# A change to a kernel

A Trainium2 kernel in Tile. Each change is traced through the code before it is run; then its result is given, and at the end why.

## The inputs

From the reference program:

~~~python
D_MODEL = 1024
BATCH = 1
SEQ = 256
DEPTH = 2
D_FF = 2816
CHUNK = 128
A_GROUPS = 4
A_GROUP_CH = 128
A_HALF = A_GROUPS * A_GROUP_CH
N_HEADS = 8
HEAD_DIM = 64
ATT_W = N_HEADS * HEAD_DIM
IDX_HEADS = 8
IDX_DIM = 64
TOPK_MAX = 256
Q_BLOCK = 128
ROPE_THETA = 10000.0
EPS = 1e-6
SPLIT_SIZES = (A_HALF, A_HALF, ATT_W, ATT_W, ATT_W, IDX_HEADS * IDX_DIM, IDX_DIM, IDX_HEADS, D_MODEL, D_MODEL)
SPLIT_POINTS = tuple(int(v) for v in np.cumsum(SPLIT_SIZES)[:-1])
N_IN = int(sum(SPLIT_SIZES))
CTX_LEN = 256
GRID_W = 64
N_MOD = 6
MLP_HIDDEN = 4 * D_MODEL
CONV_CH = D_MODEL // 2
CONV_W = 31
DIFF_HEADS = 4
DIFF_DQK = 64
DIFF_DV = 2 * DIFF_DQK
ROPE_BASE = 10000.0
EV_QK = DIFF_HEADS * 2 * DIFF_DQK
EV_VW = DIFF_HEADS * DIFF_DV
EV_Q0 = 2 * CONV_CH
EV_K0 = EV_Q0 + EV_QK
EV_V0 = EV_K0 + EV_QK
EVEN_IN = EV_V0 + EV_VW
EVEN_MIX = CONV_CH + EV_VW
HY_CH = D_MODEL // 2
HY_ORDER = 2
HY_SHORT_W = 3
HY_EMB = 33
HY_FFN = 64
HY_FAST = 0.3
HY_SLOW = 1.5
HY_TARGET = 1e-2
def setup_inputs(seed=0):
    out = dict(first_inputs(seed))
    for name, value in second_inputs(seed + 1).items():
        if name != "x":
            out[name + "_2"] = value
    return out
def setup_inputs(seed=0):
    import zlib
    import numpy as np
    out = dict(_drawn_inputs(seed))
    spreads = {}
    factors = {'b_gate': 8.0,
     'gmlp_ln_g': 5.067,
     'gmlp_ln_b': 8.0,
     'norm1_g_2': 3.652,
     'ev_conv_b_2': 8.0,
     'ev_ln_g_2': 7.392,
     'ev_ln_b_2': 8.0,
     'ev_lq1_2': 6.914,
     'ev_lk1_2': 8.0,
     'ev_lq2_2': 8.0,
     'ev_lk2_2': 8.0,
     'ev_subln_g_2': 6.493,
     'od_hy_short_b_2': 8.0,
     'od_hy_b1_2': 8.0,
     'od_hy_freq1_2': 8.0,
     'od_hy_b2_2': 8.0,
     'od_hy_freq2_2': 8.0,
     'od_dn_alog_f_2': 8.0,
     'od_dn_dtb_f_2': 7.927,
     'od_dn_dtb_b_2': 3.701,
     'od_dn_norm_g_2': 7.498}
    for name, (base, spread) in spreads.items():
        noise = np.random.default_rng([zlib.crc32(name.encode()), seed]).standard_normal(out[name].shape)
        drawn = base * np.exp(spread * noise) if base else spread * noise
        out[name] = jnp.asarray(drawn.astype(out[name].dtype))
    for name, factor in factors.items():
        out[name] = (out[name] * factor).astype(out[name].dtype)
    return out
~~~

## The kernel

This version passes the check below. Parts that the changes do not touch are left out, as marked.

~~~python
import math
from contextlib import ExitStack
import numpy as np
import concourse.bass as bass
from concourse import mybir
F32 = mybir.dt.float32
F32R = mybir.dt.float32r
AF = mybir.ActivationFunctionType
ALU = mybir.AluOpType
PSUM = bass.MemoryType.PSUM
P = 128
T = 256
D = 1024
# ... lines 14 to 22 stand in the diff
TWO_PI = (6.28125, 0.0019350051879882812, 3.019915981956753e-07)
PI_IN = 3.1415925
MLP = 4 * D
# ... lines 26 to 31 stand in the diff
    def __init__(s):
        s.parts, s.at, s.n = [], {}, 0
    def add(s, name, v):
        s.put(name, np.asarray(v).reshape(-1, P).T)
    def put(s, name, v):
        s.at[name] = (s.n, s.n + v.shape[1])
        s.parts.append(v)
        s.n += v.shape[1]
    def array(s):
        return np.ascontiguousarray(np.concatenate(s.parts, 1))
def _blocks(w, ms, ks, kmajor=False):
    order = [(m, k) for k in ks for m in ms] if kmajor else [(m, k) for m in ms for k in ks]
    return [w[k * P:(k + 1) * P, m * P:(m + 1) * P] for m, k in order]
def _pack(bl, ch=CH):
    out = np.zeros((-(-len(bl) // ch), P, ch * P), np.float32)
    for i, b in enumerate(bl):
        c, o = divmod(i, ch)
        out[c, :b.shape[0], o * P:o * P + b.shape[1]] = b
    return out
def _ffn_blocks(gu, down, parts):
    bl = []
    for hs in _parts(NFF, parts):
        for m in hs:
            bl += _blocks(gu, [m], range(KD)) + _blocks(gu, [NFF + m], range(KD))
        bl += _blocks(down, range(KD), hs)
    return bl
# ... lines 58 to 69 left out
def _ev_blocks(w_in, w_out):
    r8, r4 = range(8), range(4)
    a, g, q, k, v = np.split(w_in, 5, axis=1)
    bl = []
    for m in r4:
        bl += _blocks(a, [m], r8) + _blocks(g, [m], r8)
    bl += _blocks(k, r4, r8) + _blocks(v, r4, r8) + _blocks(q, r4, r8)
    return bl + _blocks(w_out, r8, [4, 5, 6, 7, 0, 1, 2, 3])
# ... lines 78 to 87 left out
def _mlp_blocks(w1, w2, parts):
    bl = []
    for hs in _parts(MLP // P, parts):
        bl += _blocks(w1, hs, range(KD)) + _blocks(w2, range(KD), hs)
    return bl
# ... lines 93 to 191 left out
def _prep(i):
    i = {k: np.asarray(v) for k, v in i.items()}
    a = {"xT": _tlay(i["x"][0])}
# ... lines 195 to 201 stand in the diff
        cols.add(f"b_gate{l}", i["b_gate"][l])
        a[f"gmlp_rows_{l}"] = np.stack([i["gmlp_ln_g"][l], i["gmlp_ln_b"][l], i["gmlp_b_s"][l].reshape(-1)])
# ... lines 204 to 206 left out
    a["ctxT"] = _tlay(i["ctx"][0])
    a["c2"] = np.stack([i["c"][0], i["c_ctx"]])
    for l in range(2):
        a[f"adaT_{l}"] = np.ascontiguousarray(i["ada_w"][l].T.reshape(48, P, D))
        cols.add(f"ada_b{l}", i["ada_b"][l])
# ... lines 212 to 221 stand in the diff
    a["ev_lam"] = np.stack([i[n][0] for n in ("ev_lq1", "ev_lk1", "ev_lq2", "ev_lk2")])
    bl = _od_blocks(i["od_w_in"][0], i["od_w_out"][0])
    a["w_od"], a["w_odc"] = _pack(bl, CH2), _pack(bl[:9 * KD], CH2)
    cols.put("hy_short_w", _tap_cols(i["od_hy_short_w"][0]))
    cols.add("hy_short_b", i["od_hy_short_b"][0])
    cols.add("hy_skip", i["od_hy_skip"][0])
    cols.put("dn_conv_w", _tap_cols(i["od_dn_conv_w"][0]))
# ... lines 229 to 237 left out
def weave(main, filler, ratio):
    due = 0.0
    for _ in main:
        due += ratio
        while due >= 1.0:
            due -= 1.0
            next(filler, None)
        yield
def both(a, b):
    going = [a, b]
    while going:
        for g in list(going):
            if next(g, 0) == 0:
                going.remove(g)
            else:
                yield
def drain(gen):
    for _ in gen:
        pass
class Weights:
    def __init__(s, net, ap, ntiles):
        s.net, s.ap, s.n, s.pos = net, ap, ntiles, 0
    def take(s, k=1):
        nc, wp = s.net.nc, s.net.wp
        ch = s.ap.shape[2] // P
        c, o = divmod(s.pos, ch)
        assert o + k <= ch and s.pos + k <= s.n
# ... lines 265 to 277 stand in the diff
    def __init__(s, hi, lo):
        s.hi, s.lo = hi, lo
    def put(s, nc, k, f):
        nc.scalar.copy(s.hi[:, k], f)
        nc.vector.tensor_sub(s.lo[:, k], f, s.hi[:, k].bitcast(F32))
class Norm:
    def __init__(s, net, x, g, shift=None, sfx=""):
        s.net, s.x, s.g = net, x, g
        w = T if shift is None else TS
        pool = net.cx if sfx else net.xp
        s.s = Split(pool.tile([P, KD, TS], F32R, tag="xh" + sfx, name="xh"),
                    pool.tile([P, KD, TS], F32R, tag="xl" + sfx, name="xl"))
        s.w = w
        s.acc = net.tp.tile([P, T], F32, tag="acc", name="acc", bufs=2)
        if shift is not None:
            bc = shift[:, :, None].to_broadcast([P, KD, 2])
            net.nc.scalar.copy(s.s.hi[:, :, T:], bc)
            net.nc.vector.tensor_sub(s.s.lo[:, :, T:], bc, s.s.hi[:, :, T:].bitcast(F32))
    def feed(s, k):
        n, nc = s.net, s.net.nc
        x, g = s.x[:, k], s.g[:, k:k + 1]
        hi, lo = s.s.hi[:, k, :T], s.s.lo[:, k, :T]
        nc.scalar.activation(hi, x, AF.Copy, scale=g)
        nc.vector.scalar_tensor_tensor(lo, x, g, hi.bitcast(F32), op0=ALU.mult, op1=ALU.subtract)
# ... lines 302 to 307 left out
        if k == KD - 1:
            s.finish()
    def feed_all(s):
        for k in range(KD):
            s.feed(k)
        return s
    def finish(s):
        n, nc = s.net, s.net.nc
# ... lines 316 to 319 left out
        s.R = n.tp.tile([P, T], F32, tag="R", name="R", bufs=4)
        nc.scalar.copy(s.R, n.rows(s.rt)[:, :T])
class Net:
# ... lines 323 to 329 stand in the diff
        s.mmp = st.enter_context(tc.tile_pool(name="mm", bufs=5, space=PSUM))
        s.msp = st.enter_context(tc.tile_pool(name="ms", bufs=3, space=PSUM))
        s.x = s.xp.tile([P, KD, T], F32, tag="x", name="x")
# ... lines 333 to 345 left out
        return s.tp.tile([P, w], dt, tag=tag, name=tag, **({"bufs": bufs} if bufs else {}))
# ... lines 347 to 349 left out
        return s.msp.tile([P, 512], F32, tag="ms", name="ms")
# ... lines 351 to 365 left out
    def mm3(s, ps, whi, wlo, xhi, xlo, start, stop):
        mm = s.nc.tensor.matmul
        mm(ps, whi, xhi, start=start, stop=False)
        mm(ps, whi, xlo, start=False, stop=False)
        mm(ps, wlo, xhi, start=False, stop=stop)
    def lin(s, w, sp, ks, n=T):
        ps = s.mm()
        ks = list(ks)
        for k in ks:
            hi, lo = w.take()
            s.mm3(ps[:, :n], hi, lo, sp.hi[:, k, :n], sp.lo[:, k, :n], k == ks[0], k == ks[-1])
        return ps[:, :n]
    def linc(s, w, nr):
        return s.lin(w, nr.s, range(KD), TS)
    def scaled(s, out, ps, R, func=AF.Identity, scale=1.0):
        nc = s.nc
        t = s.tmp("t")
        nc.vector.tensor_mul(t, ps[:, :T], R)
        b = s.tmp("sh", 1, bufs=6)
        nc.scalar.activation(b, ps[:, T:T + 1], AF.Copy, scale=scale)
        nc.scalar.activation(out, t, func, bias=b, scale=scale)
    def lin_tok(s, w, sp):
        pss = [s.mm(), s.mm()]
        for k in range(KD):
            hi, lo = w.take(4)
            for b in range(2):
                t = slice(b * P, (b + 1) * P)
                s.mm3(pss[b], sp.hi[:, k, t], sp.lo[:, k, t], hi, lo, k == 0, k == KD - 1)
        return pss
    def ffn(s, name, nr, nxt, parts):
        nc = s.nc
        w = Weights(s, s.a["w_" + name], 3 * NFF * KD)
        parts = _parts(NFF, parts)
        with s.tc.tile_pool(name=name, bufs=1) as pool:
            n = max(len(hs) for hs in parts)
            h = Split(pool.tile([P, n, T], F32R, name="hh"), pool.tile([P, n, T], F32R, name="hl"))
            for hs in parts:
                for m in range(len(hs)):
                    pg = s.lin(w, nr.s, range(KD))
                    pu = s.lin(w, nr.s, range(KD))
                    g = s.tmp("t")
                    nc.vector.tensor_mul(g, pg, nr.R)
                    t = s.tmp("t2")
                    nc.scalar.activation(t, g, AF.Silu)
                    f = s.tmp("t3")
                    s.last = nc.vector.tensor_mul(f, pu, t).ins
                    h.put(nc, m, f)
                    yield
                for m in range(KD):
                    ps = s.lin(w, h, range(len(hs)))
                    t = s.tmp("t2")
                    nc.vector.scalar_tensor_tensor(t, ps, 0.5, nr.R, op0=ALU.mult, op1=ALU.mult)
                    s.last = nc.vector.tensor_add(s.x[:, m], s.x[:, m], t).ins
                    if hs is parts[-1]:
                        nxt.feed(m)
                    yield
# ... lines 422 to 426 left out
    def rope(s, ps, dst, cosR, sinR, perm):
        nc = s.nc
        raw = s.tmp("t")
# ... lines 430 to 432 left out
        t1 = s.tmp("t2")
        nc.vector.tensor_mul(t1, raw, cosR)
        t2 = s.tmp("t3")
        nc.vector.tensor_mul(t2, p2[:, :T], sinR)
        nc.vector.tensor_add(dst, t1, t2)
    def mixer(s, l, nr, nxt):
        nc, tc = s.nc, s.tc
        w = Weights(s, s.a[f"w_mix_{l}"], 40 + 32 * 5 + 96 * 2 + 64)
        R, rt = nr.R, nr.rt
        with tc.tile_pool(name=f"mix{l}", bufs=1) as pool, tc.tile_pool(name=f"mixt{l}", bufs=3) as tp:
            def tile(sh, name, dt=F32, tag=None):
                return pool.tile([P] + sh, dt, name=name, tag=tag or name)
# ... lines 445 to 451 left out
            hb = tile([16], "hb")
# ... lines 453 to 457 left out
            raw = tile([T], "kiraw")
            nc.scalar.copy(raw, s.lin(w, nr.s, range(KD)))
            qi = tile([4, T], "qi")
            for m in range(4):
                s.rope(s.lin(w, nr.s, range(KD)), qi[:, m], cosR, sinR, c("perm32"))
                if m == 0:
# ... lines 464 to 469 left out
                    t2 = s.tmp("t3")
# ... lines 471 to 578 left out
            def values(h, sm):
                r0, hp = 64 * (h % 2), h // 2
                if h % 2 == 0:
                    pos[hp] = s.ms()
                po = pos[hp]
# ... lines 584 to 591 left out
                if h % 2:
                    nc.scalar.copy(o.hi[:, hp], po[:, :T])
                    nc.vector.tensor_sub(o.lo[:, hp], po[:, :T], o.hi[:, hp].bitcast(F32))
# ... lines 595 to 599 left out
            for i in range(8):
                steps.append(lambda i=i: (gate(8 + i), part_a(i)))
# ... lines 602 to 609 left out
            y = Split(tile([8, T], "yh", F32R, "kq"), tile([8, T], "yl", F32R, "ya_in"))
            for m in range(8):
                ps = s.lin(w, o, range(4))
                t = s.tmp("t2")
                nc.vector.scalar_tensor_tensor(t, th[8 + m], 1.0, ps, op0=ALU.add, op1=ALU.mult)
                nc.vector.tensor_add(t, t, th[m])
                y.put(nc, m, t)
            for m in range(KD):
                ps = s.lin(w, y, range(KD))
                s.last = nc.vector.scalar_tensor_tensor(s.x[:, m], ps, 0.5, s.x[:, m], op0=ALU.mult, op1=ALU.add).ins
                nxt.feed(m)
                yield
    def ada(s, pool):
        nc = s.nc
        cb = []
        for st in range(2):
            t = pool.tile([P, D], F32, name=f"cond{st}")
            nc.sync.dma_start(t, s.a["c2"][st].partition_broadcast(P))
            nc.scalar.activation(t, t, AF.Silu)
            cb.append(t)
# ... lines 630 to 648 left out
    def mod(s, st, l, i):
        return s.mods[st, l][:, i * 8:i * 8 + 8]
# ... lines 651 to 662 stand in the diff
                    f, f2 = s.tmp("t2"), s.tmp("t3")
                    s.scaled(f, s.linc(w, nr), nr.R, AF.Relu)
                    nc.scalar.activation(f2, f, AF.Square)
                    h.put(nc, m, f2)
                    yield
                for m in range(KD):
                    ps = s.lin(w, h, range(HP))
                    x = s.xs[st][:, m]
                    nc.vector.scalar_tensor_tensor(x, ps, s.mod(st, l, 5)[:, m:m + 1], x, op0=ALU.mult, op1=ALU.add)
                    if hs is parts[-1]:
                        nxt.feed(m)
                    yield
    def even_shared(s, pool):
# ... lines 676 to 678 left out
        lv = s.tmp("t2").rearrange("p (a b) -> p a b", a=4)
# ... lines 680 to 693 left out
    def even(s, st, nr, pool, cat):
        nc = s.nc
        w = Weights(s, s.a["w_ev"], 28 * KD)
        R, lat = nr.R, st == 0
# ... lines 698 to 710 left out
        def some(n):
            for _ in range(n):
                while convs and next(convs[0], 0) == 0:
                    convs.pop(0)
        for m in range(4):
            a, th = s.tmp("t2"), s.tmp("t3")
            s.scaled(a, s.linc(w, nr), R)
            s.scaled(th, s.linc(w, nr), R, AF.Tanh, 0.5)
# ... lines 719 to 722 left out
            y = pool.tile([P, T], F32, name=f"conv{m}")
            us.append(y)
            convs.append(taps(u, y, m))
            some(TAPS)
            yield
        def rope(dst, raw):
# ... lines 729 to 731 left out
            nc.tensor.matmul(p2[:, :T], s.ev("perm16"), raw, start=True, stop=True)
# ... lines 733 to 737 left out
        def head(dst):
            raw = s.tmp("t2") if lat else dst
# ... lines 740 to 745 left out
        for h in range(4):
            raw = s.tmp("t2")
# ... lines 748 to 785 left out
        def merge(b, po):
            ss = s.tmp("ss", 4)
            on = pool.tile([P, 4, P], F32, tag="on", name="on", bufs=1)
# ... lines 789 to 798 left out
            hi, lo = (z[:, 4:8, b * P:(b + 1) * P] for z in (cat.hi, cat.lo))
# ... lines 800 to 842 left out
        s.n2[st] = nxt = s.norm(st, 0, 1)
# ... lines 844 to 849 left out
    def hyena_filters(s, pool):
# ... lines 851 to 874 left out
        dec = c("decay").rearrange("p (b c) -> p b c", b=2)
        s.hy_rinv = s.cp.tile([P, 2, 4], F32, name="hy_rinv")
        for o in range(2):
# ... lines 878 to 900 left out
            od = [pool.tile([P, 512], F32, tag=f"fo{b}", name="fo", bufs=1) for b in range(2)]
# ... lines 902 to 912 left out
                r = pool.tile([P, 512], F32, tag="spec", name="spec", bufs=1)
# ... lines 914 to 916 left out
    def conv(s, out, src, w, taps, bias=None):
        nc = s.nc
        for j in range(taps):
            if j == 0 and bias is not None:
                nc.vector.tensor_scalar(out, src[:, :T], w[:, 0:1], bias, op0=ALU.mult, op1=ALU.add)
            elif j == 0:
                nc.vector.tensor_scalar(out, src[:, :T], w[:, 0:1], None, op0=ALU.mult)
            else:
                nc.vector.scalar_tensor_tensor(out, src[:, j:j + T], w[:, j:j + 1], out, op0=ALU.mult, op1=ALU.add)
    def padded(s, pool, ps, R, left, right):
        u = pool.tile([P, left + T + right], F32, tag="pad", name="pad", bufs=2)
        s.nc.gpsimd.memset(u[:, :left], 0.0)
        s.nc.gpsimd.memset(u[:, left + T:], 0.0)
        s.scaled(u[:, left:left + T], ps, R)
        return u
    def tok(s, rows):
        out = []
        for b in range(2):
# ... lines 935 to 937 left out
            out.append(ps)
        return out
    def delta_gates(s, pool, ps, R, sfx, rows):
        nc = s.nc
        tl = lambda n: pool.tile([P, 2, 8], F32, name=n + sfx)
        rest = s.tmp("t2")
        s.scaled(rest, ps, R)
# ... lines 945 to 948 left out
        beta, gc, egc, bk, kd, egl = (tl(n) for n in ("beta", "gc", "egc", "bk", "kd", "egl"))
# ... lines 950 to 970 left out
        for b in range(2):
            o = b * 16
            nc.tensor.matmul(pc[:, o:o + 4], s.od("trif"), z[:, b, 0:4], start=True, stop=True)
            nc.tensor.matmul(pc[:, o + 4:o + 8], s.od("trib"), z[:, b, 4:8], start=True, stop=True)
# ... lines 975 to 977 left out
        nc.vector.tensor_sub(kd, pcv[:, :, 8:16], gc)
        nc.scalar.activation(kd, kd, AF.Exp)
# ... lines 980 to 982 left out
        return dict(beta=beta, gc=gc, egc=egc, bk=bk, kd=kd, egl=egl)
    def l2tok(s, src, toks, feat, scale=1.0):
        nc = s.nc
        for b, ps in enumerate(s.tok(src)):
            ss = s.tmp("ss", 4)
            pv = ps.rearrange("p (h d) -> p h d", h=4)
            tv = toks[b]
            for h in range(4):
                nc.scalar.activation(tv[:, h], pv[:, h], AF.Square, accum_out=ss[:, h:h + 1])
            rr = s.rsqrt(ss, 1.0)
            if scale != 1.0:
                nc.vector.tensor_scalar(rr, rr, scale, None, op0=ALU.mult)
            nc.vector.tensor_tensor(tv, pv, rr[:, :, None].to_broadcast([P, 4, P]), op=ALU.mult)
            pt = s.ms()
# ... lines 997 to 1003 stand in the diff
        new = lambda tag, bufs: gp.tile([P, H, P], F32, tag=tag, name=tag, bufs=bufs)
        v4 = lambda ps: ps.rearrange("p (h c) -> p h c", h=H)
        bc = lambda v: v[:, :, None].to_broadcast([P, H, P])
        m4 = lambda m: m[:, None, :].to_broadcast([P, H, P])
        hd = lambda d: slice(4 * d, 4 * d + 4)
        at = lambda i, d: i if d == 0 else 1 - i
        dA = s.dp.tile([2, 2, H, P + 1, P], F32, name=f"dA{st}")
        dX = s.dp.tile([2, 64, 256], F32, name=f"dX{st}")
        ATs, Xs, XTs, atts, Xc = {}, {}, {}, {}, {}
        def transpose_to(dst, src):
            pt = s.ms()
            for h in range(H):
                nc.tensor.transpose(v4(pt)[:, h], src[:, h], s.c("ident"))
            nc.scalar.copy(dst, v4(pt))
            return dst
        def prep(i, d):
            b, dn = at(i, d), "fb"[d]
            blk = slice(b * P, (b + 1) * P)
            G = new("w", 3)
            nc.vector.tensor_tensor(G, m4(s.c("ident")), bc(g["gc"][:, b, hd(d)]), op=ALU.mult)
            ps = s.ms()
            mm(ps, s.c("ones"), G.rearrange("p h c -> p (h c)"), start=True, stop=True)
            pk = s.ms()
            for h in range(H):
                mm(v4(pk)[:, h], f["kT"][:, h, blk], f["kT"][:, h, blk], start=True, stop=True)
            dec = new("dec", 1)
            for h in range(H):
                nc.vector.scalar_tensor_tensor(dec[:, h], v4(ps)[:, h], g["gc"][:, b, 4 * d + h:4 * d + h + 1],
                                               s.od("big" + dn), op0=ALU.subtract, op1=ALU.max)
            nc.scalar.activation(dec, dec, AF.Exp, scale=-1.0)
            yield
            A = new("A", 2)
            for h in range(H):
                nc.vector.scalar_tensor_tensor(A[:, h], v4(pk)[:, h], g["beta"][:, b, 4 * d + h:4 * d + h + 1], dec[:, h],
                                               op0=ALU.mult, op1=ALU.mult)
            pq = None
            if o_sum is not None:
                pq = s.ms()
                for h in range(H):
# ... lines 1043 to 1052 stand in the diff
            A, X, tmp = t16("A16"), t16("X16"), t16("t16")
            base = dA[i]
            nc.sync.dma_start(A[:64], bass.AP(tensor=base.tensor, offset=base.offset,
                                              ap=[[16 * P + 16, 64], [P, 16], [1, 16]]))
            nc.gpsimd.memset(X[:64], 0.0)
            nc.gpsimd.memset(X[:64].rearrange("p i j -> p (i j)")[:, ::17], 1.0)
            yield
            for r in range(1, 16):
                nc.vector.tensor_tensor(tmp[:64, :r, :r], X[:64, :r, :r].rearrange("p j c -> p c j"),
                                        A[:64, r, None, :r].to_broadcast([64, r, r]), op=ALU.mult)
                nc.vector.tensor_reduce(X[:64, r, :r], tmp[:64, :r, :r], axis=mybir.AxisListType.X, op=ALU.add, negate=True)
# ... lines 1064 to 1075 stand in the diff
                                    Xc[i][:, hd(d), None, :].to_broadcast([P, H, 8, 16]),
                                    s.od("blk16")[:, None, :, None].to_broadcast([P, H, 8, 16]), op=ALU.mult)
            transpose_to(*((X, XT) if d else (XT, X)))
            yield
            for sz in (16, 32, 64):
                pz = s.ms()
                for h in range(H):
                    mm(v4(pz)[:, h], AT[:, h], X[:, h], start=True, stop=True)
                Z = new("w", 3)
                nc.vector.tensor_tensor(Z, v4(pz), m4(s.od(f"m{dn}{sz}")), op=ALU.mult)
                yield
                pd = s.ms()
                if sz == 64:
                    for h in range(H):
                        mm(v4(pd)[:, h], Z[:, h], XT[:, h], start=True, stop=True)
                    nc.vector.tensor_tensor(XT, XT, v4(pd), op=ALU.subtract)
                else:
                    for h in range(H):
                        mm(v4(pd)[:, h], XT[:, h], Z[:, h], start=True, stop=True)
                    nc.vector.tensor_tensor(X, X, v4(pd), op=ALU.subtract)
                    yield
                    transpose_to(XT, X)
                yield
        def state(i, d):
# ... lines 1100 to 1109 stand in the diff
                    mm(v4(pw)[:, h], kb[:, h], XT[:, h], start=True, stop=True)
                nw = new("w", 3)
                nc.scalar.activation(nw, v4(pw), AF.Copy, scale=-1.0)
                yield
            pv = s.mm()
            for h in range(H):
# ... lines 1116 to 1122 stand in the diff
                po = s.mm()
                for h in range(H):
                    mm(v4(po)[:, h], atts[i, d][:, h], vn[:, h], start=True, stop=True)
                o = v4(o_sum[:, b])
# ... lines 1127 to 1131 left out
                for h in range(H):
                    mm(v4(po)[:, h], f["qT"][:, h, blk], Sd[:, h], start=True, stop=True)
                for h in range(H):
                    nc.vector.scalar_tensor_tensor(o[:, h], v4(po)[:, h], g["egc"][:, b, 4 * d + h:4 * d + h + 1], o[:, h],
                                                   op0=ALU.mult, op1=ALU.add)
# ... lines 1137 to 1143 stand in the diff
                mm(v4(psn)[:, h], kd[:, h], vn[:, h], start=True, stop=True)
            if first:
                nc.scalar.copy(Sd, v4(psn))
            else:
                for h in range(H):
                    nc.vector.scalar_tensor_tensor(Sd[:, h], Sd[:, h], g["egl"][:, b, 4 * d + h:4 * d + h + 1], v4(psn)[:, h],
# ... lines 1150 to 1170 stand in the diff
            raw = []
            for m in range(4):
                u = s.padded(rp, s.linc(w, nr), nr.R, 2, 2)
                y = s.tmp("t2")
                s.conv(y, u, cw[:, (o + m) * 5:(o + m + 1) * 5], 5)
                z = rp.tile([P, T], F32, tag="raw", name="raw", bufs=5)
                nc.scalar.activation(z, y, AF.Silu)
                raw.append(z)
                yield
            if name == "q":
                f["qT"] = pool.tile([P, 4, T], F32, tag="qT", name="qT")
                s.l2tok(raw, [gp.tile([P, 4, P], F32, tag="w", name="qn", bufs=3) for _ in range(2)], f["qT"], P ** -0.5)
            else:
                tokm = pool.tile([P, 2, 4, P], F32, name=name + "tok")
                f[name] = tokm
                if name == "v":
                    for b, ps in enumerate(s.tok(raw)):
                        nc.scalar.copy(tokm[:, b], ps.rearrange("p (h d) -> p h d", h=4))
                else:
                    f["kT"] = pool.tile([P, 4, T], F32, tag="kT", name="kT")
                    s.l2tok(raw, [tokm[:, 0], tokm[:, 1]], f["kT"])
            yield
# ... lines 1193 to 1216 stand in the diff
            zt = []
            for ps in s.tok(z):
                t = hp.tile([P, 512], F32, tag="zt", name="zt", bufs=2)
                nc.scalar.copy(t, ps)
                zt.append(t)
            Y = {}
            for t in range(2):
                Z = []
                for ri in range(2):
                    ps = s.mm()
                    for b in range(2):
# ... lines 1228 to 1251 stand in the diff
                    nc.tensor.matmul(ps[:, :T], Y[i // 2, i % 2][:, m * P:(m + 1) * P], idft[:, i], start=i == 0, stop=i == 3)
                zs = s.tmp("t2")
                nc.scalar.activation(zs, z[m], AF.Copy, scale=s.col("hy_skip")[:, o * 4 + m:o * 4 + m + 1])
                nc.vector.scalar_tensor_tensor(zs, ps[:, :T], s.hy_rinv[:, o, m:m + 1], zs, op0=ALU.mult, op1=ALU.add)
# ... lines 1256 to 1282 stand in the diff
                nc.vector.tensor_tensor(on, o, rr[:, :, None].to_broadcast([P, 4, P]), op=ALU.mult)
# ... lines 1284 to 1290 stand in the diff
                nc.scalar.copy(dcat.hi[:, :, t], fo)
                nc.vector.tensor_sub(dcat.lo[:, :, t], fo, dcat.hi[:, :, t].bitcast(F32))
            for m in range(KD):
# ... lines 1294 to 1319 stand in the diff
        for l in range(2):
            nx = Norm(s, s.x, s.col(f"mix_norm{l}"))
            drain(weave(s.ffn(f"ffn1_{l}", nr, nx, FFN_PARTS[1, l]), ada, ADA[0]))
            nr = Norm(s, s.x, s.col(f"ffn2_norm{l}"))
            drain(weave(s.mixer(l, nx, nr), ada, ADA[1]))
            if l == 0:
                nx = Norm(s, s.x, s.col("ffn1_norm1"))
                with tc.tile_pool(name="filters", bufs=1) as pool:
                    hf = s.hyena_filters(pool)
                    drain(weave(weave(s.ffn("ffn2_0", nr, nx, FFN_PARTS[2, 0]), ada, ADA[0]), hf, 0.8))
                    drain(hf)
# ... lines 1331 to 1369 stand in the diff
        s.wp.release()
def kernel(**inputs):
    import concourse.bacc as bacc
    import concourse.tile as tile
    from concourse.bass_utils import run_bass_kernel_spmd
# ... lines 1375 to 1377 left out
    out = nc.dram_tensor("out", (P, KD, T), F32, kind="ExternalOutput").ap()
    with tile.TileContext(nc) as tc, ExitStack() as st:
        Net(tc, nc, a, at, st).run(out)
    r = run_bass_kernel_spmd(nc, [arrays], core_ids=[0]).results[0]["out"]
    return np.ascontiguousarray(r.transpose(1, 0, 2).reshape(D, T).T)[None]
~~~

## The check

Each version is built for the chip and then run in the instruction-level simulator with its race detector on. The run must end, and the outputs must be finite and agree with the reference within bounds. A version can fail by a data race, a semaphore race, a deadlock, NaN or inf, wrong values, a read of memory that it has not written, or a refusal by the build. The simulator fills memory that was never written with NaN and refuses most reads of bytes that still belong to an earlier tile. Tile gives a tile its slot at its first write; tiles of one tag take their slots in the order in which the code first writes them, while other ready work may be reordered; a deadlock over slots is found when the kernel is built. The race detector takes semaphore waits and drains, with what follows from them, as order. Queue order serves between TensorE's matmuls and transposes, except in the row-tile case below; on another engine it does not order a compute instruction's write after an earlier compute instruction's read, whatever the distance. It also counts as data races, when nothing orders them, two engines on one PSUM bank and 32-partition quadrant, reads included; two matmuls from different row tiles of one tiling mode into one bank and quadrant; and two Pool instructions in which different Q7 cores both read or both write the same 16 partitions, the cores being counted from each operand's start partition. A wait on an engine's compute instruction covers its earlier compute instructions. Most reads of SBUF or PSUM bytes last written under another tensor's name are refused, padding included.

## Change 1, to the kernel above

~~~diff
--- before.py
+++ after.py
@@ -14,9 +14,9 @@
 KD = D // P
 DFF = 2816
 NFF = DFF // P
-CH = 16
-CH2 = 12
-NRAW2 = 2
+CH = 8
+CH2 = 6
+BUFS, BUFS2 = (4, 4), (4, 4)
 NEG = -1.0e30
 GONE = -3.0e38
 EPS = 1e-6
@@ -26,6 +26,7 @@
 FFN_PARTS = {(1, 0): 1, (2, 0): 1, (1, 1): 1, (2, 1): 2}
 MLP_PARTS = {(0, 0): 4, (1, 0): 4, (0, 1): 2}
 ADA = (1.5, 0.5)
+CTX = (1.2, 1.3, 1.3, 2.0)
 TAPS = 7
 TS = T + 2
 class Cols:
@@ -195,7 +196,8 @@
     cols = Cols()
     for l in range(2):
         for w in (1, 2):
-            a[f"w_ffn{w}_{l}"] = _pack(_ffn_blocks(i[f"ffn{w}_w_gu"][l], i[f"ffn{w}_w_down"][l], FFN_PARTS[w, l]))
+            a[f"w_ffn{w}_{l}"] = _pack(_ffn_blocks(i[f"ffn{w}_w_gu"][l], i[f"ffn{w}_w_down"][l], FFN_PARTS[w, l]),
+                                       CH2 if (w, l) == (2, 1) else CH)
             cols.add(f"ffn{w}_norm{l}", i[f"ffn{w}_norm"][l])
         a[f"w_mix_{l}"] = _pack(_mix_blocks(i["w_in"][l], i["w_pa"][l], i["w_pb"][l], i["w_out"][l]))
         cols.add(f"mix_norm{l}", i["mix_norm"][l])
@@ -212,10 +214,9 @@
         cols.add(f"norm1_{l}", i["norm1_g"][l])
         cols.add(f"norm2_{l}", i["norm2_g"][l])
         for st in range(2 - l):
-            a[f"w_mlp_{st}{l}"] = _pack(_mlp_blocks(i["mlp_w1"][l], i["mlp_w2"][l], MLP_PARTS[st, l]),
-                                        CH if st else CH2)
+            a[f"w_mlp_{st}{l}"] = _pack(_mlp_blocks(i["mlp_w1"][l], i["mlp_w2"][l], MLP_PARTS[st, l]), CH2)
     cols.add("final_g", i["final_g"])
-    a["w_ev"] = _pack(_ev_blocks(i["ev_w_in"][0], i["ev_w_out"][0]))
+    a["w_ev"] = _pack(_ev_blocks(i["ev_w_in"][0], i["ev_w_out"][0]), CH2)
     cols.put("ev_conv_w", _tap_cols(i["ev_conv_w"][0]))
     for n in ("ev_conv_b", "ev_ln_g", "ev_ln_b", "ev_subln_g"):
         cols.add(n, i[n][0])
@@ -265,13 +266,11 @@
         if o == 0:
             w = min(ch, s.n - s.pos) * P
             raw = wp.tile([P, ch * P], F32, tag="raw", name="raw", bufs=s.net.nraw)
-            s.hi = wp.tile([P, ch * P], F32R, tag="whi", name="whi", bufs=2)
-            s.lo = wp.tile([P, ch * P], F32R, tag="wlo", name="wlo", bufs=2)
+            s.hi = wp.tile([P, ch * P], F32R, tag="whi", name="whi", bufs=s.net.nsplit)
+            s.lo = wp.tile([P, ch * P], F32R, tag="wlo", name="wlo", bufs=s.net.nsplit)
             nc.sync.dma_start(raw[:, :w], s.ap[c, :, :w])
-            for b in range(0, w, ch * P // 2):
-                e = min(w, b + ch * P // 2)
-                nc.scalar.activation(s.hi[:, b:e], raw[:, b:e], AF.Copy)
-                nc.vector.tensor_sub(s.lo[:, b:e], raw[:, b:e], s.hi[:, b:e].bitcast(F32))
+            nc.scalar.activation(s.hi[:, :w], raw[:, :w], AF.Copy)
+            nc.vector.tensor_sub(s.lo[:, :w], raw[:, :w], s.hi[:, :w].bitcast(F32))
         s.pos += k
         return s.hi[:, o * P:(o + k) * P], s.lo[:, o * P:(o + k) * P]
 class Split:
@@ -323,7 +322,7 @@
     def __init__(s, tc, nc, a, at, st):
         s.tc, s.nc, s.a, s.at = tc, nc, a, at
         s.cp = st.enter_context(tc.tile_pool(name="const", bufs=1))
-        s.wp, s.nraw = tc.alloc_tile_pool(name="weights", bufs=2, side="right"), 3
+        s.wp, s.nraw, s.nsplit = tc.alloc_tile_pool(name="weights", bufs=2, side="right"), *BUFS
         s.dp = st.enter_context(tc.tile_pool(name="dram", bufs=1, space=bass.MemoryType.DRAM))
         s.xp = st.enter_context(tc.tile_pool(name="x", bufs=1))
         s.tp = st.enter_context(tc.tile_pool(name="temps", bufs=3))
@@ -651,12 +650,12 @@
     def norm(s, st, l, which):
         i = 3 * which
         return Norm(s, s.xs[st], s.mod(st, l, i + 1), s.mod(st, l, i), sfx="c" if st else "")
-    def mlp(s, st, l, nr, nxt):
+    def mlp(s, st, l, nr, nxt, side="left"):
         nc = s.nc
         w = Weights(s, s.a[f"w_mlp_{st}{l}"], 2 * KD * MLP // P)
         parts = _parts(MLP // P, MLP_PARTS[st, l])
         HP = len(parts[0])
-        with s.tc.tile_pool(name=f"mlp{st}{l}", bufs=1) as pool:
+        with s.tc.tile_pool(name=f"mlp{st}{l}", bufs=1, side=side) as pool:
             h = Split(pool.tile([P, HP, T], F32R, name="mh"), pool.tile([P, HP, T], F32R, name="ml"))
             for hs in parts:
                 for m in range(HP):
@@ -997,7 +996,7 @@
             for h in range(4):
                 nc.tensor.transpose(pt[:, h * P:(h + 1) * P], tv[:, h], s.c("ident"))
             nc.scalar.copy(feat[:, :, b * P:(b + 1) * P], pt.rearrange("p (h t) -> p h t", h=4))
-    def delta(s, st, f, gp, o_sum):
+    def delta(s, st, f, gp, ap, o_sum):
         nc = s.nc
         mm, H = nc.tensor.matmul, 4
         g, S = f["g"], s.S
@@ -1043,10 +1042,10 @@
                     mm(v4(pq)[:, h], f["qT"][:, h, blk], f["kT"][:, h, blk], start=True, stop=True)
                 nc.vector.tensor_tensor(dec, v4(pq), dec, op=ALU.mult)
             yield
-            ATs[i, d] = transpose_to(new("AT", 3), A)
+            ATs[i, d] = transpose_to(new("AT", 4), A)
             nc.sync.dma_start(dA[i, d, :, :P].rearrange("h r c -> r h c"), ATs[i, d] if d else A)
             if pq is not None:
-                atts[i, d] = transpose_to(new("attT", 2), dec)
+                atts[i, d] = transpose_to(ap.tile([P, H, P], F32, tag="attT", name="attT", bufs=4), dec)
             yield
         def solve(i):
             t16 = lambda tag: gp.tile([P, 16, 16], F32, tag=tag, name=tag, bufs=1)
@@ -1064,12 +1063,12 @@
                 if r % 4 == 3:
                     yield
             nc.sync.dma_start(dX[i], X[:64].rearrange("p i j -> p (i j)"))
-            Xc[i] = gp.tile([P, 8, 16], F32, tag="Xc", name="Xc", bufs=1)
+            Xc[i] = gp.tile([P, 8, 16], F32, tag="Xc", name="Xc", bufs=2)
             nc.sync.dma_start(Xc[i], bass.AP(tensor=dX[i].tensor, offset=dX[i].offset, ap=[[16, P], [2048, 8], [1, 16]]))
             yield
         def inverse(i, d):
             dn, AT = "fb"[d], ATs[i, d]
-            X, XT = new("X", 2), new("XT", 3)
+            X, XT = new("X", 2), new("XT", 4)
             XTs[i, d] = XT
             full = XT if d else X
             nc.vector.tensor_tensor(full.rearrange("p h (b j) -> p h b j", b=8),
@@ -1100,10 +1099,10 @@
             b, first = at(i, d), o_sum is None and i == 0
             XT, Sd = XTs[i, d], S[d]
             blk = slice(b * P, (b + 1) * P)
-            vb = new("vb", 1)
+            vb = new("A", 2)
             nc.vector.tensor_tensor(vb, f["v"][:, b], bc(g["beta"][:, b, hd(d)]), op=ALU.mult)
             if not first:
-                kb = new("kb", 1)
+                kb = new("X", 2)
                 nc.vector.tensor_tensor(kb, f["k"][:, b], bc(g["bk"][:, b, hd(d)]), op=ALU.mult)
                 pw = s.ms()
                 for h in range(H):
@@ -1116,7 +1115,7 @@
                 mm(v4(pv)[:, h], XT[:, h], vb[:, h], start=True, stop=first)
                 if not first:
                     mm(v4(pv)[:, h], nw[:, h], Sd[:, h], start=False, stop=True)
-            vn = new("vn", 1)
+            vn = new("vn", 2)
             nc.scalar.copy(vn, v4(pv))
             yield
             if o_sum is not None:
@@ -1137,7 +1136,7 @@
                 yield
                 if i == 1:
                     return
-            kd = new("kb", 1)
+            kd = new("X", 2)
             nc.vector.tensor_tensor(kd, f["k"][:, b], bc(g["kd"][:, b, hd(d)]), op=ALU.mult)
             psn = s.mm()
             for h in range(H):
@@ -1150,21 +1149,23 @@
                                                    op0=ALU.mult, op1=ALU.add)
             yield
         for i in range(2):
-            yield from prep(i, 0)
-            yield from prep(i, 1)
+            yield from both(prep(i, 0), prep(i, 1))
+        for i in range(2):
             yield from solve(i)
+        for i in range(2):
             yield from both(inverse(i, 0), inverse(i, 1))
-            yield from state(i, 0)
-            yield from state(i, 1)
+        for i in range(2):
+            yield from both(state(i, 0), state(i, 1))
     def odd_shared(s, pool):
         rows = pool.tile([P, 2, 8], F32, name="dn_rows")
         s.nc.sync.dma_start(rows, s.a["dn_rows"].partition_broadcast(P))
         s.od = s.consts_of(pool, "od")
         s.dn_rows = rows
         s.S = [pool.tile([P, 4, P], F32, name=f"S{d}") for d in range(2)]
-    def delta_feats(s, st, w, nr, pool, gp, rp, f):
+    def delta_feats(s, st, w, nr, rp, f, pool=None):
         nc = s.nc
         cw = s.col("dn_conv_w")
+        gp, pool = s.op[1], pool or s.op[2]
         f["g"] = s.delta_gates(pool, s.linc(w, nr), nr.R, "", s.dn_rows)
         yield
         for name, o in (("k", 4), ("v", 8), ("q", 0))[:2 if st else 3]:
@@ -1193,24 +1194,19 @@
     def odd_ctx(s, nr, pool, gp):
         w = Weights(s, s.a["w_odc"], 9 * KD)
         f = {}
-        yield from s.delta_feats(1, w, nr, pool, gp, pool, f)
-        yield from s.delta(1, f, gp, None)
-    def hyena(s, hp, w, nr, cat):
+        yield from s.delta_feats(1, w, nr, pool, f, pool)
+        yield from s.delta(1, f, gp, None, None)
+    def hyena(s, hp, w, nr):
         nc = s.nc
         c = s.consts_of(hp, "dft")
         dft = c("dft").rearrange("p (b f) -> p b f", b=2)
         idft = c("idft").rearrange("p (b t) -> p b t", b=4)
-        uvx = []
+        v = hp.tile([P, 4, T], F32, tag="hyv", name="hyv")
+        uvx = [v[:, m] for m in range(4)] + [hp.tile([P, T], F32, name=f"hy{m}") for m in range(4, 12)]
         hw, hb = s.col("hy_short_w"), s.col("hy_short_b")
         for m in range(12):
             u = s.padded(hp, s.linc(w, nr), nr.R, 1, 1)
-            y = hp.tile([P, T], F32, name=f"hy{m}")
-            s.conv(y, u, hw[:, m * 3:m * 3 + 3], 3, hb[:, m:m + 1])
-            uvx.append(y)
-            yield
-        s.sg = hp.tile([P, 4, T], F32, name="sgate")
-        for m in range(4):
-            s.scaled(s.sg[:, m], s.linc(w, nr), nr.R, AF.Silu)
+            s.conv(uvx[m], u, hw[:, m * 3:m * 3 + 3], 3, hb[:, m:m + 1])
             yield
         z = uvx[0:4]
         for o in range(2):
@@ -1228,24 +1224,25 @@
                         fs = slice((2 * ri + t) * P, (2 * ri + t + 1) * P)
                         nc.tensor.matmul(ps, dft[:, b, fs], zt[b], start=b == 0, stop=b == 1)
                     Z.append(ps)
-                hr, hi = (hp.tile([P, 512], F32, tag=f"spec{i}", name="spec") for i in range(2))
+                hr, hi = (hp.tile([P, 512], F32, tag=f"spec{i}", name="spec", bufs=2 - i) for i in range(2))
                 nc.sync.dma_start(hr, s.hy_dram[o, t])
                 nc.sync.dma_start(hi, s.hy_dram[o, 2 + t])
                 hn = hr
                 if t == 0:
                     hn = hp.tile([P, 512], F32, tag="spec2", name="spec")
                     nc.sync.dma_start(hn, s.hy_dram[o, 4])
-                yr, yi = (hp.tile([P, 512], F32, tag=f"Y{i}{t}", name="Y") for i in range(2))
+                yi = hp.tile([P, 512], F32, tag="hyi", name="hyi", bufs=2)
+                nc.vector.tensor_mul(yi, Z[1], hn)
                 t1 = hp.tile([P, 512], F32, tag="hyt", name="hyt", bufs=1)
                 nc.vector.tensor_mul(t1, Z[1], hi)
-                nc.vector.tensor_mul(yr, Z[0], hr)
-                nc.vector.tensor_sub(yr, yr, t1)
-                t2 = hp.tile([P, 512], F32, tag="hyt", name="hyt", bufs=1)
-                nc.vector.tensor_mul(t2, Z[0], hi)
-                nc.vector.tensor_mul(yi, Z[1], hn)
-                nc.vector.tensor_add(yi, yi, t2)
-                Y[0, t], Y[1, t] = yr, yi
+                nc.vector.tensor_mul(hi, Z[0], hi)
+                nc.vector.tensor_mul(hr, Z[0], hr)
+                nc.vector.tensor_add(yi, yi, hi)
+                nc.vector.tensor_sub(hr, hr, t1)
+                Y[0, t], Y[1, t] = hr, yi
                 yield
+            if o == 1:
+                s.hy_cat = Split(hp.tile([P, 4, T], F32R, tag="hyv", name="cath"), hp.tile([P, 4, T], F32R, name="catl"))
             for m in range(4):
                 ps = s.ms()
                 for i in range(4):
@@ -1256,27 +1253,35 @@
                 x = uvx[4 + 4 * o + m]
                 nc.vector.tensor_mul(x, x, zs)
                 if o == 1:
-                    cat.put(nc, m, x)
+                    s.hy_cat.put(nc, m, x)
             yield
             z = uvx[4:8]
-    def odd_lat(s, nr, nxt, gp):
+        s.sg = hp.tile([P, 4, T], F32, name="sgate")
+        for m in range(4):
+            s.scaled(s.sg[:, m], s.linc(w, nr), nr.R, AF.Silu)
+            yield
+    def odd_lat(s, nr, nxt, ctx):
         nc, tc = s.nc, s.tc
         w = Weights(s, s.a["w_od"], 37 * KD)
-        with tc.tile_pool(name="odl", bufs=1, side="right") as pool:
-            f = {}
-            with tc.tile_pool(name="odr", bufs=1, side="left") as rp:
-                drain(s.delta_feats(0, w, nr, pool, gp, rp, f))
+        f = {}
+        rp = tc.alloc_tile_pool(name="odr", bufs=1, side="left")
+        odl = weave(s.delta_feats(0, w, nr, rp, f), ctx, CTX[3])
+        drain(odl)
+        drain(ctx)
+        rp.release()
+        s.cx.release()
+        od, gp, pool = s.op
+        if True:
             hp = tc.alloc_tile_pool(name="hy", bufs=1, side="left")
-            cat = Split(hp.tile([P, 4, T], F32R, name="cath"), hp.tile([P, 4, T], F32R, name="catl"))
             o_sum = pool.tile([P, 2, 512], F32, name="o_sum")
-            hy = s.hyena(hp, w, nr, cat)
-            drain(weave(s.delta(0, f, gp, o_sum), hy, 0.5))
+            hy = s.hyena(hp, w, nr)
+            drain(weave(s.delta(0, f, gp, hp, o_sum), hy, 0.5))
             drain(hy)
             dcat = Split(pool.tile([P, 4, T], F32R, tag="kT", name="dcath"), pool.tile([P, 4, T], F32R, tag="qT", name="dcatl"))
             for b in range(2):
                 ss = s.tmp("ss", 4)
                 o = o_sum[:, b].rearrange("p (h v) -> p h v", h=4)
-                on = gp.tile([P, 4, P], F32, tag="vb", name="on", bufs=1)
+                on = gp.tile([P, 4, P], F32, tag="A", name="on", bufs=2)
                 for h in range(4):
                     nc.scalar.activation(on[:, h], o[:, h], AF.Square, accum_out=ss[:, h:h + 1])
                 rr = s.rsqrt(ss, 1.0 / P)
@@ -1284,7 +1289,7 @@
                 pt = s.ms()
                 for h in range(4):
                     nc.tensor.transpose(pt[:, h * P:(h + 1) * P], on[:, h], s.c("ident"))
-                fo = gp.tile([P, 4, P], F32, tag="vn", name="fo", bufs=1)
+                fo = gp.tile([P, 4, P], F32, tag="vn", name="fo", bufs=2)
                 t = slice(b * P, (b + 1) * P)
                 nc.vector.scalar_tensor_tensor(fo, pt.rearrange("p (h t) -> p h t", h=4), s.col("dn_norm_g"),
                                                s.sg[:, :, t], op0=ALU.mult, op1=ALU.mult)
@@ -1294,26 +1299,24 @@
                 ps = s.mm()
                 for k in range(8):
                     hi, lo = w.take()
-                    z = (cat, dcat)[k // 4]
+                    z = (s.hy_cat, dcat)[k // 4]
                     s.mm3(ps[:, :T], hi, lo, z.hi[:, k % 4], z.lo[:, k % 4], k == 0, k == 7)
                 x = s.x[:, m]
                 nc.vector.scalar_tensor_tensor(x, ps[:, :T], s.mod(0, 1, 2)[:, m:m + 1], x, op0=ALU.mult, op1=ALU.add)
                 nxt.feed(m)
             hp.release()
+            for p in (pool, gp, od):
+                p.release()
     def out(s, nr, dst):
         for m in range(KD):
             y = s.tmp("t")
             s.nc.vector.scalar_tensor_tensor(y, s.x[:, m], s.col("final_g")[:, m:m + 1], nr.R, op0=ALU.mult, op1=ALU.mult)
             s.nc.sync.dma_start(dst[:, m], y)
-    def open_ctx(s):
-        s.cx = s.tc.alloc_tile_pool(name="ctx", bufs=1, side="left")
-        s.xs = [s.x, s.cx.tile([P, KD, T], F32, name="xc")]
-        s.nc.sync.dma_start(s.xs[1], s.a["ctxT"])
     def narrow(s):
         s.wp.release()
-        s.wp, s.nraw = s.tc.alloc_tile_pool(name="weights2", bufs=2, side="right"), NRAW2
-    def run(s, dst):
-        nc, tc = s.nc, s.tc
+        s.wp, s.nraw, s.nsplit = s.tc.alloc_tile_pool(name="weights2", bufs=2, side="right"), *BUFS2
+    def first_block(s):
+        tc = s.tc
         nr = Norm(s, s.x, s.col("ffn1_norm0")).feed_all()
         apool = tc.alloc_tile_pool(name="ada", bufs=1, side="left")
         ada = s.ada(apool)
@@ -1331,39 +1334,46 @@
                 nr = nx
         drain(ada)
         apool.release()
-        s.open_ctx()
+        return nr
+    def context(s, xc):
+        tc = s.tc
+        c1 = s.norm(1, 0, 0).feed_all()
+        with tc.tile_pool(name="evc", bufs=1, side="right") as pool:
+            cat = Split(s.cx.tile([P, KD, T], F32R, tag="xhc", name="cath"), s.cx.tile([P, KD, T], F32R, tag="xlc", name="catl"))
+            yield from s.even(1, c1, pool, cat)
+        c1 = s.norm(1, 1, 0)
+        yield from s.mlp(1, 0, s.n2[1], c1, "right")
+        xc.release()
+        s.op = [tc.alloc_tile_pool(name=n, bufs=1, side="right") for n in ("od", "odg", "odl")]
+        s.odd_shared(s.op[0])
+        with tc.tile_pool(name="odc", bufs=1, side="right") as pool:
+            yield from s.odd_ctx(c1, pool, s.op[1])
+    def run(s, dst):
+        nc, tc = s.nc, s.tc
+        nr = s.first_block()
+        s.narrow()
+        s.cx = tc.alloc_tile_pool(name="ctx", bufs=1, side="left")
+        xc = tc.alloc_tile_pool(name="xc", bufs=1, side="right")
+        s.xs = [s.x, xc.tile([P, KD, T], F32, name="xc")]
+        nc.sync.dma_start(s.xs[1], s.a["ctxT"])
         kv = tc.alloc_tile_pool(name="kv", bufs=1, side="left")
         s.even_shared(kv)
-        c1 = s.norm(1, 0, 0).feed_all()
         s.n2 = {}
+        ctx = s.context(xc)
         nx = Norm(s, s.x, s.col("final_norm"))
-        with tc.tile_pool(name="evc", bufs=1) as pool:
-            cat = Split(s.cx.tile([P, KD, T], F32R, tag="xhc", name="cath"), s.cx.tile([P, KD, T], F32R, tag="xlc", name="catl"))
-            ce = s.even(1, c1, pool, cat)
-            drain(weave(s.ffn("ffn2_1", nr, nx, FFN_PARTS[2, 1]), ce, 1.2))
-            drain(ce)
+        drain(weave(s.ffn("ffn2_1", nr, nx, FFN_PARTS[2, 1]), ctx, CTX[0]))
         for m in range(KD):
             nc.vector.scalar_tensor_tensor(s.x[:, m], s.x[:, m], s.col("final_norm")[:, m:m + 1], nx.R,
                                            op0=ALU.mult, op1=ALU.mult)
         n1 = s.norm(0, 0, 0).feed_all()
-        c1 = s.norm(1, 1, 0)
         with tc.tile_pool(name="evl", bufs=1) as pool:
             cat = Split(pool.tile([P, KD, T], F32R, name="cath"), pool.tile([P, KD, T], F32R, name="catl"))
-            cm = s.mlp(1, 0, s.n2[1], c1)
-            drain(weave(s.even(0, n1, pool, cat), cm, 1.3))
-            drain(cm)
+            drain(weave(s.even(0, n1, pool, cat), ctx, CTX[1]))
         kv.release()
-        s.narrow()
-        with tc.tile_pool(name="od", bufs=1, side="right") as od, tc.tile_pool(name="odg", bufs=2, side="right") as gp:
-            s.odd_shared(od)
-            n1 = s.norm(0, 1, 0)
-            with tc.tile_pool(name="odc", bufs=1, side="right") as pool:
-                co = s.odd_ctx(c1, pool, gp)
-                drain(weave(s.mlp(0, 0, s.n2[0], n1), co, 0.9))
-                drain(co)
-            s.cx.release()
-            n2 = s.norm(0, 1, 1)
-            s.odd_lat(n1, n2, gp)
+        n1 = s.norm(0, 1, 0)
+        drain(weave(s.mlp(0, 0, s.n2[0], n1), ctx, CTX[2]))
+        n2 = s.norm(0, 1, 1)
+        s.odd_lat(n1, n2, ctx)
         nf = Norm(s, s.x, s.col("final_g"))
         drain(s.mlp(0, 1, n2, nf))
         s.out(nf, dst)
~~~

### Trace

1. The hunks in order.
   - Constants: `CH` 16 to 8, `CH2` 12 to 6; `BUFS`, `BUFS2` replace `NRAW2`; `CTX` is added.
   - `_prep`: `w_ffn2_1`, every `w_mlp_*` and `w_ev` are packed by `CH2`.
   - `Weights.take`: tags `whi`, `wlo` get `nsplit` slots; one split per chunk instead of halves.
   - `Net.__init__`: `nsplit` is set.
   - `mlp`: a `side` argument.
   - `delta`: `attT` moves to pool `ap` with 4 slots; `AT` 4, `XT` 4, `Xc` 2, `vn` 2; `vb` takes tag `A`, `kb` and `kd` take tag `X`; `prep` and `state` run in pairs through `both`.
   - `delta_feats`, `odd_ctx`: pools come from `s.op`.
   - `hyena`: tag `hyv` shared by `v` and `cath`, products in place in `hr` and `hi`, `sgate` last.
   - `odd_lat`, `context`, `run`: context work becomes one generator woven through three latent phases; pools `xc`, `od`, `odg`, `odl` open and close by hand.

2. Weight chunks. Does `assert o + k <= ch` break with 6 blocks? `lin` takes 1 each time. `lin_tok` takes 4, which would fail at o = 4 of 6 (4 + 4 = 8). The printed `_ev_blocks` list is m-major for k, v and q, which is the layout that single takes read; `w_mix` stays at `CH` = 8, where o = 0 and 4 both fit. Calls in left-out lines cannot be tested. For the printed takes this closes.

3. Chunk size against the pool. The first block reads `CH` = 8 arrays from pool `weights`; `s.narrow()` now precedes `ffn2_1`, and all later arrays are `CH2`. Slots are not mixed in size. A partial last chunk writes and reads only `:w`. Closed.

4. Weight order with `sgate` last. `w_od` has 37 groups of 8: `delta_feats` takes 1 + 12, `hyena` 12, then `s.sg` 4, the output 8, and 13 + 12 + 4 + 8 = 37. The convolution between takes nothing from `w`, so the sequence is the old one. `s.sg` is read in `fo` only after `drain(hy)`. Closed.

5. `hyena` in place. At t = 1 `hn = hr`, and `tensor_mul(yi, Z[1], hn)` stands before `tensor_mul(hr, Z[0], hr)`. `t1` reads `hi` before `tensor_mul(hi, Z[0], hi)`. Result: yr = Z0·hr − Z1·hi and yi = Z1·hn + Z0·hi, as before. `hr` has `bufs=2 - i` = 2 slots for the two live `Y[0, t]`, and `hyi` has 2. `cath` under `hyv` waits for `v`, whose last reads are in o = 0, as `z = uvx[4:8]` follows. Each VectorE product still has one PSUM input, as the Trainium skill's PSUM page requires. Closed.

6. Pools. Is `s.op` set before `delta_feats(0)` uses it? ctx gets 45 steps from `ffn2_1` (38 yields at 1.2), then even(0) steps at 1.3, then 83 from `mlp(0,0)` (64 yields at 1.3). Context needs its even phase plus 64 mlp steps (4 parts of 8 + 8). The even count is partly left out, but the margin is wide. Right side order is `xc`, then `evc` and the mlp pool closed, then `xc.release()`, then the three `op` pools with `odc` on top: a stack. Left: `odr` is released before `s.cx`. No printed line violates this. A full space total cannot be formed.

7. `prep` under `both`. Each `prep` yields three times: after `dec` is exponentiated, after `A` and `pq`, and after `AT` and `attT`. `both` alternates one step of each. Latent case, `o_sum` not None, i = 0, in code order:
   - a1: `ps0 = s.ms()`, `pk0 = s.ms()`, `dec0 = new("dec", 1)`.
   - b1: `ps1`, `pk1`, `dec1 = new("dec", 1)`.
   - a2: `A0` reads `pk0` and `dec0`; `pq0 = s.ms()`; `dec0 = pq0 * dec0`.
   - b2: `A1` reads `pk1` and `dec1`; `pq1 = s.ms()`; `dec1 = pq1 * dec1`.
   - a3: `transpose_to(new("AT", 4), A)` takes a `pt = s.ms()`; then `transpose_to(ap.tile(... tag="attT" ...), dec)` takes another `pt` and reads `dec0`.

   The question is whether `dec1` can ever get the only `dec` slot.

8. Hold the slots by hand. `msp` has `bufs=3`, one tag `ms`. `ps0` takes slot 0, `pk0` slot 1, `ps1` slot 2. `dec0` is written and `ps0` freed; `pk1` takes slot 0. `dec1` must wait until `dec0` is released, and the last access of `dec0` is the `attT` transpose in a3. `A0` runs from `pk0` and `dec0`, freeing slot 1; `pq0` takes slot 1, is multiplied into `dec0`, and slot 1 is freed again. Next in the tag is `pq1`: its matmuls read only `f["qT"]` and `f["kT"]`, so it is ready and takes slot 1.
   Now `ms` holds:
   - `ps1`, freed only by the subtraction that writes `dec1`;
   - `pk1`, freed only by `A1`, which reads `dec1`;
   - `pq1`, freed only by `dec1 = pq1 * dec1`.

   All three wait for `dec1`, and `dec1` waits for `dec0`.

9. Can a3 free `dec0` anyway? Its first transpose needs a `pt` from `ms`, and the `attT` transpose needs another. Both are first written after `pq1` in the code, and tiles of one tag are first written in that order, so neither `pt` can pass `pq1` to take slot 1. No other copy of `dec` exists: `dec` keeps `new("dec", 1)` while `AT`, `attT` and `XT` were widened to 4. Reordering other ready work does not help, since every holder waits for `dec1`. Filler from `hyena` shares `msp` through `s.ms()`, which can only take slots, never add any. The cycle dec1 → dec0's release → `pt` → `ms` slot → dec1 is closed.

10. Would the old order have met it? There `yield from prep(i, 0)` ended before `prep(i, 1)`, so `dec0` had its last reader before `ps1` was written. The cycle comes from the new interleaving.

11. The context pass of `delta` has `o_sum` None. Then `pq` is never made and `dec0`'s last reader is `A0`. With `ps1` and `pk1` held in slots 2 and 0, `A0` needs only `pk0` and `dec0`, so `dec0` is freed and `dec1` proceeds. That pass closes; the fault is confined to the latent pass.

12. Remaining slot changes. `state` pairs use `vb` in `A` (2 slots), `kb` then `kd` in `X` (2), `vn` (2): one per direction in flight. `kd` waits for a `kb` read by `pw`, which is earlier work. In `inverse`, the `XT` tiles of both i fit 4 slots. `solve` stores to `dX[i]`, one region per i, and `Xc` has 2 slots. Nothing here comes before step 8.

13. Forecast. The weight repacking, the in-place `hyena` products and the pool order close on printed lines. The paired `prep` in the latent delta net needs a second `dec` while the first is held by transposes that cannot get a PSUM slot. This follows on every schedule, because the order within tags `ms` and `dec` is fixed. The build should find the slot deadlock before any simulation; the only rival that could come earlier is a space refusal, which cannot be totalled here.

Verdict before the run: it deadlocks (chance of passing: 4 in 100).

### Result

The version deadlocked.

~~~text
DeadlockException: Deadlock detected!
Tile X16_25878 (needed by I-25881, InstMemset from kernel.py::1056) is waiting for a slot of tag 'X16' (without tag= or offset=, a tile's tag is its name) of pool 'odg' (bufs=1); all of that tag's slots are held by X16_25707.
Tile xh_24416 (needed by I-24419, InstTensorCopy from kernel.py::293) is waiting for a slot of tag 'xh' (without tag= or offset=, a tile's tag is its name) of pool 'x' (bufs=1); all of that tag's slots are held by xh_20586.
Tile spec_26121 (needed by I-26123, InstDMACopy from kernel.py::1229) is waiting for a slot of tag 'spec1' of pool 'hy' (bufs=1); all of that tag's slots are held by spec_26087.
Tile spec_26212 (needed by I-26214, InstDMACopy from kernel.py::1228) is waiting for a slot of tag 'spec0' of pool 'hy' (bufs=2); all of that tag's slots are held by spec_26086, spec_26120.
Tile spec_26216 (needed by I-26217, InstDMACopy from kernel.py::1233) is waiting for a slot of tag 'spec2' of pool 'hy' (bufs=1); all of that tag's slots are held by spec_26090.
Tile dec_25291 (needed by I-25292, InstTensorScalarPtr from kernel.py::1030) is waiting for a slot of tag 'dec' (without tag= or offset=, a tile's tag is its name) of pool 'odg' (bufs=1); all of that tag's slots are held by dec_25276.
Tile t2_26176 (needed by I-26177, InstActivation from kernel.py::1251) is waiting for a slot of tag 't2' (without tag= or offset=, a tile's tag is its name) of pool 'temps' (bufs=3); all of that tag's slots are held by t2_26149, t2_26158, t2_26167.
Tile ms_25415 (needed by I-25416, InstMatmult from kernel.py::1015) is waiting for a slot of tag 'ms' (without tag= or offset=, a tile's tag is its name) of pool 'ms' (bufs=3); all of that tag's slots are held by ms_25284, ms_25286, ms_25366.
[cut]
~~~

## Trying a fix

Steps 8 and 9 found it: `dec_25291` is dec1, `dec_25276` dec0, `ms_25284` and `ms_25286` ps1 and pk1, `ms_25366` likely pq1, `ms_25415` the blocked `pt`. Paired `prep` needs two live `dec`; `new("w", 3)` holds dec0, G1 and dec1 without new space.

~~~diff
--- before.py
+++ after.py
@@ -1026,5 +1026,5 @@
             for h in range(H):
                 mm(v4(pk)[:, h], f["kT"][:, h, blk], f["kT"][:, h, blk], start=True, stop=True)
-            dec = new("dec", 1)
+            dec = new("w", 3)
             for h in range(H):
                 nc.vector.scalar_tensor_tensor(dec[:, h], v4(ps)[:, h], g["gc"][:, b, 4 * d + h:4 * d + h + 1],
~~~

In code order at most dec0, G1 and dec1 are live under `w`, so dec1 gets a slot while dec0 waits for its transpose. `Z` and `nw` come after the last `dec` reader. The pool shrinks by 2 KiB per partition, so space is no new risk. What remains is a second fault hidden behind the first, such as slots in left-out lines of `state` or a race that only the simulator shows. Chance of passing: 80 in 100.

The patched version passed the check.

The run confirms that a slot for the second `dec` was what the build lacked, and that no second fault lay behind it for the check; the patched version was not run on a chip. The patch cures the fault and keeps `prep` paired. It gives up the separate `dec` slot: `G`, `dec`, `Z`, `nw` and `qn` now share three. Raising `dec` to 2 slots is untested, and would take 2 KiB more per partition than the failing version.

## Why change 1 failed

The check's text gives one deciding rule: tiles of one tag are first written in code order. The other is Tile's: a slot is freed only after its tile's last access. A deadlock over slots is found when the kernel is built. Before the change, `yield from prep(i, 0)` finished before `prep(i, 1)` began, so the first `dec` had met its last reader before the second was wanted, and one slot sufficed.

On a chip. The build stops while the instructions are being ordered, so no program exists and nothing reaches a chip.

The trace in hindsight. Step 8 decided it, with step 9 closing the cycle, and both hold against the message and the run of the patched version.

The recounts hold: 38 yields at 1.2 give 45 steps, 64 at 1.3 give 83, and 13 + 12 + 4 + 8 = 37. Step 1 miscounts the latent phases: the context generator is woven through four, the fourth being `weave(s.delta_feats(0, w, nr, rp, f), ctx, CTX[3])` in `odd_lat`. The deadlock does not turn on that.

Steps 2 and 6 leaned partly on left-out lines: the `lin_tok` calls, the even phase's yields and the space total. The passing run settles these for the patched version, whose pool `odg` is 2 KiB per partition smaller than the failing one's. It also bears out the outcome of step 12: the remaining slot changes do not stop the build. It does not test step 11, since the patch changes `dec` in the context pass too; that step rests on its count of the slots.

To carry over. When two generators that ran one after the other are interleaved, recount every shared tag with both runs live up to each tile's last reader. A one-slot tile whose last reader needs a PSUM slot deadlocks if the second run's PSUM tiles hold every slot of that PSUM tag while they wait for the one slot.
